# A change to a kernel

A Trainium2 kernel in raw Bass. Each change is traced through the code before it is run; then its result is given, and at the end why.

## The inputs

From the reference program:

~~~python
D_MODEL = 1024
BATCH = 1
SEQ = 512
DEPTH = 2
ATT_HEAD_DIM = 64
ATT_DIM = D_MODEL // 2
ATT_HEADS = ATT_DIM // ATT_HEAD_DIM
Q_BLOCK = 128
CONV_DIM = D_MODEL // 2
CONV_WIDTH = 3
POOL_WINDOWS = (2, 4, 8, 16)
N_POOL_GROUPS = len(POOL_WINDOWS)
POOL_DIM = D_MODEL // 2
POOL_GROUP_DIM = POOL_DIM // N_POOL_GROUPS
N_BRANCHES = 3
BRANCH_DIM = D_MODEL // 2
IN_COLS = 3 * ATT_DIM + 3 * CONV_DIM + POOL_DIM + N_BRANCHES * D_MODEL
PEER_HEADS = 8
N_KEYS = 128
N_EXPERTS = N_KEYS * N_KEYS
PEER_QUERY_DIM = 256
PEER_HALF_DIM = PEER_QUERY_DIM // 2
PEER_TOPK = 16
PEER_TOKEN_CHUNK = 128
PLE_DIM = 256
RMS_EPS = 1e-6
kernel_name = "hybrid_stickbreak_conv_pool_peer"
_drawn_inputs = setup_inputs
def setup_inputs(seed: int = 0) -> dict:
    key = jax.random.key(seed)
    ks = jax.random.split(key, 20)
    def nrm(k, shape, scale):
        return jax.random.normal(k, shape, jnp.float32) * scale
    return {
        "x": nrm(ks[0], (BATCH, SEQ, D_MODEL), 1.0),
        "p": nrm(ks[1], (DEPTH, BATCH, SEQ, PLE_DIM), 1.0),
        "norm_mix": 1.0 + nrm(ks[2], (DEPTH, D_MODEL), 0.02),
        "w_in": nrm(ks[3], (DEPTH, D_MODEL, IN_COLS), D_MODEL ** -0.5),
        "q_norm": 1.0 + nrm(ks[4], (DEPTH, ATT_HEAD_DIM), 0.02),
        "k_norm": 1.0 + nrm(ks[5], (DEPTH, ATT_HEAD_DIM), 0.02),
        "conv_w": nrm(ks[6], (DEPTH, CONV_WIDTH, CONV_DIM), CONV_WIDTH ** -0.5),
        "pool_w": nrm(ks[7], (DEPTH, N_POOL_GROUPS, POOL_GROUP_DIM, POOL_GROUP_DIM), POOL_GROUP_DIM ** -0.5),
        "pool_scale": 1.0 + nrm(ks[8], (DEPTH, POOL_DIM), 0.02),
        "w_branch": nrm(ks[9], (DEPTH, N_BRANCHES, BRANCH_DIM, D_MODEL), BRANCH_DIM ** -0.5),
        "w_out": nrm(ks[10], (DEPTH, D_MODEL, D_MODEL), D_MODEL ** -0.5),
        "norm_ffn": 1.0 + nrm(ks[11], (DEPTH, D_MODEL), 0.02),
        "w_query": nrm(ks[12], (DEPTH, D_MODEL, PEER_HEADS * PEER_QUERY_DIM), D_MODEL ** -0.5),
        "sub_keys": nrm(ks[13], (DEPTH, PEER_HEADS, 2, N_KEYS, PEER_HALF_DIM), PEER_HALF_DIM ** -0.5),
        "expert_u": nrm(ks[14], (DEPTH, N_EXPERTS, D_MODEL), D_MODEL ** -0.5),
        "expert_v": nrm(ks[15], (DEPTH, N_EXPERTS, D_MODEL), PEER_HEADS ** -0.5),
        "norm_ple": 1.0 + nrm(ks[16], (DEPTH, D_MODEL), 0.02),
        "w_ple_gate": nrm(ks[17], (DEPTH, D_MODEL, D_MODEL), D_MODEL ** -0.5),
        "w_ple_proj": nrm(ks[18], (DEPTH, PLE_DIM, D_MODEL), PLE_DIM ** -0.5),
    }
def setup_inputs(seed=0):
    import zlib
    import numpy as np
    out = dict(_drawn_inputs(seed))
    spreads = {}
    factors = {'q_norm': 4.365, 'k_norm': 4.07, 'pool_scale': 2.696, 'norm_ple': 32.829}
    for name, (base, spread) in spreads.items():
        noise = np.random.default_rng([zlib.crc32(name.encode()), seed]).standard_normal(out[name].shape)
        drawn = base * np.exp(spread * noise) if base else spread * noise
        out[name] = __import__('jax').numpy.asarray(drawn.astype(out[name].dtype))
    for name, factor in factors.items():
        out[name] = (out[name] * factor).astype(out[name].dtype)
    return out
~~~

## The kernel

This version passes the check below. Parts that the changes do not touch are left out, as marked.

~~~python
import concourse.bass as bass
from concourse import mybir
from contextlib import ExitStack, contextmanager
P = 128
D, SEQ, DEPTH = 1024, 512, 2
DC = D // P
DH, SCALE_ROOT = 64, 8.0
NBLK = SEQ // P
PAIRS = 4
GROUPS = 4
NB = 3
HP, NK, TOPK = 16, 128, 16
# ... lines 13 to 15 left out
RING, RAW, AHEAD = 8, 4, 4
# ... lines 17 to 25 left out
N_U = N_QRY + HP
N_V = N_U + NK
N_PT = N_V + NK
N_PLE = N_PT + 4
# ... lines 30 to 73 left out
class Steps:
    def __init__(self, eng, sem, passed):
        self.eng, self.sem, self.base, self.k, self.passed = eng, sem, 0, 0, passed
    def link(self, ins, apart=False):
        self.k += 1
        ins.then_inc(self.sem, 1)
        self.eng.wait_ge(self.sem, self.base + self.k)
        if apart:
            self.eng.sem_inc(self.passed, 1)
# ... lines 83 to 90 left out
def trunk_kernel(nc, xT, stream, keys, vec, out):
    f32, f32r, u32 = mybir.dt.float32, mybir.dt.float32r, mybir.dt.uint32
# ... lines 93 to 101 left out
    def sb(name, off, shape, dt=f32):
        return nc.alloc_sbuf_tensor_at(name, shape, dt, offset=off)
    KB = 1024
    o_h, o_c, o_raw, o_ring, o_x = area(16 * KB), area(4 * KB), area(16 * KB), area(64 * KB), area(32 * KB)
    o_r, o_t, o_b = area(32 * KB), area(19 * KB), area(24 * KB)
# ... lines 107 to 113 left out
    tri_r = sb("tri_r", o_c + 1536, [P, P], f32r)
    ones_r = sb("ones_r", o_c + 2048, [P, P], f32r)
# ... lines 116 to 121 left out
    lo = [sb(f"lo{i}", o_ring + 8 * KB * i + 4 * KB, [P, 1024], f32r) for i in range(RING)]
    xh = sb("xh", o_x, [P, DC, SEQ], f32r)
    xl = sb("xl", o_x + 16 * KB, [P, DC, SEQ], f32r)
    brh = sb("brh", o_x, [P, 2, GROUPS, SEQ], f32r)
    brl = sb("brl", o_x + 16 * KB, [P, 2, GROUPS, SEQ], f32r)
    sq = sb("sq", o_t + 39 * KB, [P, 2, SEQ])
    sqs = sb("sqs", o_t + 36 * KB, [P, SEQ])
    rs = [sb("rs_mix", o_t + 16 * KB, [P, SEQ]), sb("rs_ffn", o_t + 36 * KB + 512, [P, SEQ]), sb("rs_ple", o_t + 8 * KB, [P, SEQ])]
    rs2 = sb("rs2", o_t + 12800, [P, SEQ])
    rsT = sb("rsT", o_c + 3776, [P, NBLK])
    xn = [sb(f"xn{c}", o, [P, SEQ]) for c, o in enumerate(
# ... lines 133 to 156 stand in the diff
    ml = sb("ml", o_r + 32 * KB, [P, DC, SEQ], f32r)
    keyhl = sb("keyhl", o_r, [P, HP, 2, NK], f32r)
    qh = sb("qh", o_r + 16 * KB, [P, 2, SEQ], f32r)
    ql = sb("ql", o_r + 20 * KB, [P, 2, SEQ], f32r)
    keyraw = sb("keyraw", o_r + 24 * KB, [P, HP, NK])
    SC = sb("SC", o_t, [P, NBLK, HP, NK])
    tabs = sb("tabs", o_t + 32 * KB, [P, 2, M])
    S2 = sb("S2", o_r, [P, HP, NK])
    eqj = sb("eqj", o_r, [P, PH, TOPK, TOPK])
    cand = sb("cand", o_r + 8 * KB, [P, PH, TOPK, TOPK])
    eqi = sb("eqi", o_r + 8 * KB, [P, PH, TOPK, TOPK])
    cand2 = sb("cand2", o_r, [P, PH, TOPK * TOPK])
    o_s = o_r + 16 * KB
    hv = sb("hv", o_s, [P, HP, TOPK])
    hx = sb("hx", o_s + KB, [P, HP, TOPK], u32)
    hxf = sb("hxf", o_s + 2 * KB, [P, HP, TOPK])
    tv = sb("tv", o_s + 3 * KB, [P, PH, TOPK])
    tx = sb("tx", o_s + 3 * KB + 512, [P, PH, TOPK], u32)
    txa = sb("txa", o_s + 4 * KB, [P, 2, PH, TOPK], u32)
    txf = sb("txf", o_s + 5 * KB, [P, 2, PH, TOPK])
    ex = sb("ex", o_s + 6 * KB, [P, PH, TOPK])
    ssum = sb("ssum", o_t + 38 * KB, [P, 2, PH])
    slot3 = sb("slot3", o_s + 6 * KB + 512, [P, 3, PH, TOPK])
    found = sb("found", o_r + 16 * KB, [P, 2, 2, 4, NK], f32r)
    LB = sb("LB", o_r + 24 * KB, [P, 2, 4, 2, NK], f32r)
    gates = sb("gates", o_t + 35 * KB, [P, 2, M], f32r)
    eo = sb("eo", o_t + 39 * KB, [P, 2, SEQ])
    stage = [sb("stage0", o_t, [P, NK, TB]), sb("stage1", o_r, [P, NK, TB])]
    cell = [sb(f"cell{i}", o_r + 512 * i, [P, PH, TOPK]) for i in range(4)]
    celli = [sb(f"celli{i}", o_r + 2 * KB + 512 * i, [P, PH, TOPK], u32) for i in range(2)]
    tail_h = sb("tail_h", o_t + 36 * KB + 512, [P, SLOTS], u32)
    tail_v = sb("tail_v", o_t + 37 * KB, [P, SLOTS], u32)
    tail_g = sb("tail_g", o_t + 37 * KB + 512, [P, SLOTS])
    ah = sb("ah", o_r, [P, 2, EG, M], f32r)
    al = sb("al", o_r + 12 * KB, [P, 2, EG, M], f32r)
    af = sb("af", o_r + 24 * KB, [P, EG, M])
    gb = sb("gb", o_t, [P, 2, NTB, EG * TB])
    eb = sb("eb", o_t + 12 * KB, [P, 2, EG, M])
# ... lines 195 to 198 left out
    vout = sb("vout", o_r, [P, MT, D])
    ge = sb("ge", o_t + 16 * KB, [P, 2, SEQ])
    pj = sb("pj", o_t + 20 * KB, [P, DC, SEQ])
    ctx = ExitStack()
    with ctx:
        banks = ctx.enter_context(nc.psum_tensor("banks", [P, 8, SEQ], f32))
# ... lines 205 to 210 stand in the diff
        raw_in = [sem(f"raw_in{i}") for i in range(RAW)]
        hi_split = sem("hi_split")
        lo_split = sem("lo_split")
        tile_done = sem("tile_done")
# ... lines 215 to 224 left out
        xn_ready, xh_ready, xl_ready, x_read = sem("xn_ready"), sem("xh_ready"), sem("xl_ready"), sem("x_read")
        rs_ready, rs_turned = sem("rs_ready"), sem("rs_turned")
        gate_scaled, ple_scaled, pj_out = sem("gate_scaled"), sem("ple_scaled"), sem("pj_out")
        ple_added = sem("ple_added")
# ... lines 229 to 237 stand in the diff
        sc_high = sem("sc_high")
        keys_hi, keys_lo, qh_ready, scores_out, sc_ready = sem("keys_hi"), sem("keys_lo"), sem("qh_ready"), sem("scores_out"), sem("sc_ready")
        top_ready, ex_ready, slots_ready, turned, tabs_ready = sem("top_ready"), sem("ex_ready"), sem("slots_ready"), sem("turned"), sem("tabs_ready")
        found_ready = sem("found_ready")
        hot_ready, hot_added, gates_low = sem("hot_ready"), sem("hot_added"), sem("gates_low")
        hot_used = sem("hot_used")
        staged = sem("staged")
        table_out = [sem("table_out0"), sem("table_out1")]
# ... lines 246 to 252 stand in the diff
        def late_bank(m):
            return bank[(1, 0, 7, 3)[m - EARLY_PJ]]
        def apart(eng):
            eng.sem_inc(passed, 1)
# ... lines 257 to 262 left out
        def _(sp):
            def load(n, at):
                for r in range(RAW):
                    sp.wait_ge(lo_split, n + (r + 1))
                    sp.dma_start(raw[r][:, :], stream[bass.ds(at + r, 1), :, :].rearrange("a p n -> (a p) n"))\
                      .then_inc(raw_in[r], 16)
            with sp.Fori(0, DEPTH) as l:
# ... lines 270 to 278 left out
                for z, at in enumerate((1, 3, 5, 6)):
# ... lines 280 to 288 left out
        def _(pool):
            steps = Steps(pool, pool_step, passed)
# ... lines 291 to 297 left out
            for r in (0, DH):
                steps.link(pool.memset(headones[r:r + DH, r:r + DH], 1.0))
# ... lines 300 to 303 left out
            def keep_later(buf, sb_, done):
                d = buf[sb_][:, 0:P]
                pool.affine_select(out=d, in_=d, compare_op=ALU.is_gt, fill=0.0,
                                   base=0, pattern=[[1, P]], channel_multiplier=-1).then_inc(done, 1)
            def gather_squares(o):
                pool.wait_ge(sq_ready, o * DC + 2)
                pool.tensor_tensor(sqs[:, :], sq[:, 0, :], sq[:, 1, :], ALU.add).then_inc(sq_used, 2)
                for c in range(2, DC - 1):
                    pool.wait_ge(sq_ready, o * DC + c + 1)
                    pool.wait_ge(sq_used, 2 + o * DC + c)
                    pool.tensor_tensor(sqs[:, :], sqs[:, :], sq[:, c % 2, :], ALU.add).then_inc(sq_used, 1)
# ... lines 315 to 330 stand in the diff
                    pool.wait_ge(hi_split, n + 1)
                    pool.tensor_tensor(lo[k % RING][:, :], raw[k % RAW][:, :], hi[k % RING][:, :].bitcast(f32),
                                       ALU.subtract).then_inc(lo_split, 1)
# ... lines 334 to 338 left out
                def cells(q):
                    apart(pool)
                    pool.indirect_dma_start(hval[:, q:q + 1], None, early_cells,
                                            bass.IndirectOffsetOnAxis(tail_h[:, q:q + 1], 0)).then_inc(h_in[q // 4 % 2], 16)
                def rows(j):
# ... lines 344 to 346 left out
                    pool.indirect_dma_start(vrow[j % 4][:, :], None, stream_rows,
                                            bass.IndirectOffsetOnAxis(tail_v[:, j:j + 1], 0)).then_inc(vrow_in[j % 4], 16)
                pool.wait_ge(tail_ready, l + 1)
                pool.wait_ge(tile_done, RING + l * T + N_V)
# ... lines 351 to 363 left out
        def _(act):
# ... lines 365 to 371 left out
            def split(l, k, i=0):
                n, turn = number(l, k, i)
                w = width(k)
                act.wait_ge(raw_in[k % RAW], turn * 16 + 16)
                act.wait_ge(tile_done, n + 1)
                act.activation(hi[k % RING][:, 0:w], raw[k % RAW][:, 0:w], ACT.Copy).then_inc(hi_split, 1)
# ... lines 378 to 386 left out
            def round_h(l, k, c):
                gain = vt[:, bass.ds(l * (3 * DC) + C_GAIN + k * DC + c, 1)]
                act.activation(xh[:, c, :], hT[:, c, :], ACT.Copy, scale=gain).then_inc(xh_ready, 1)
# ... lines 390 to 406 left out
            act.activation(tri_r[:, :], negtri[:, :], ACT.Copy).then_inc(signs_ready, 1)
            act.activation(ones_r[:, :], negones[:, :], ACT.Copy).then_inc(signs_ready, 1)
            with act.Fori(0, DEPTH) as l:
                root(l, 0)
                act.wait_ge(scale_ready, l + 1)
                act.activation(rs2[:, :], rs[0][:, :], ACT.Square).then_inc(square_ready, 1)
                with act.Fori(0, PAIRS) as b:
                    s2 = l * (2 * PAIRS) + b * 2
                    act.wait_ge(dve_evac, 4 + l * V_ALL + b * 8 + 1)
                    act.activation(ksq[:, :], qb[:, :], ACT.Square).then_inc(qk_sq, 1)
                    split(l, 4, b)
                    act.wait_ge(qk_ssq, s2 + 1)
                    act.activation(qrs[:, :], bank[2][:, :], ACT.Sqrt, bias=vt[:, C_QEPS:C_QEPS + 1])\
                       .then_inc(qk_root, 1)
                    act.wait_ge(dve_evac, 4 + l * V_ALL + b * 8 + 2)
                    act.activation(ksq[:, :], kb[:, :], ACT.Square).then_inc(qk_sq, 1)
                    split(l, 5, b)
                    act.wait_ge(qk_ssq, s2 + 2)
                    act.activation(ksq[:, :], bank[3][:, :], ACT.Sqrt, scale=1.0 / DH, bias=vt[:, C_EPS:C_EPS + 1])\
# ... lines 426 to 453 stand in the diff
                def squash(j, m):
                    act.wait_ge(gate_scaled, 2 + l * (NB * DC) + j * DC + m + 1)
                    g = G3[:, bass.ds(j, 1), m, :].rearrange("p a t -> p (a t)")
# ... lines 457 to 464 left out
                for c in range(GROUPS):
                    act.wait_ge(x_read, l * X_READ + (NB - 1) * (DC - 1) + c + 1)
                    act.activation(brh[:, 0, c, :], BR[:, 0, c, :], ACT.Copy).then_inc(br_hi, 1)
                squash(NB - 1, DC - 1)
                split(l, N_GATE + DC - 1 + AHEAD, NB - 1)
                for j in range(NB):
                    if j == 1:
                        act.wait_ge(tile_done, RING + l * T + N_BR)
                    if j == 2:
                        act.wait_ge(tile_done, RING + l * T + N_BR + DC // 2)
                    for c in range(GROUPS if j else 0):
                        act.activation(brh[:, j % 2, c, :], BR[:, j, c, :], ACT.Copy).then_inc(br_hi, 1)
# ... lines 477 to 479 left out
                for m in range(DC):
# ... lines 481 to 483 left out
                    act.activation(mh[:, m, :], G3[:, 0, m, :], ACT.Copy).then_inc(mix_hi, 1)
# ... lines 485 to 489 left out
                act.wait_ge(tile_done, RING + l * T + N_QRY)
# ... lines 491 to 493 left out
                act.activation(keyhl[:, :, 0, :], keyraw[:, :, :], ACT.Copy).then_inc(keys_hi, 1)
                def take_scores(l, k):
                    act.wait_ge(scores_out, l * HP + k + 1)
                    for z in range(2):
                        part = bank[score_bank(k) + z][:, :].rearrange("p (c h k) -> p c h k", h=2, k=NK)
                        out = act.activation(SC[:, z * 2:z * 2 + 2, k, :], part[:, :, 0, :], ACT.Copy)
                    out.then_inc(sc_high, 1)
                def round_xn(c):
# ... lines 502 to 504 left out
                    act.activation(xh[:, c, :], xn[c][:, :], ACT.Copy).then_inc(xh_ready, 1)
                for k in range(HP):
# ... lines 507 to 509 left out
                    act.wait_ge(tile_done, RING + l * T + N_QRY + k + 1)
                    act.activation(qh[:, k % 2, :], bank[k % 2][:, :], ACT.Copy).then_inc(qh_ready, 1)
# ... lines 512 to 522 left out
                def dense_gelu(k, row, i=0):
                    e = k - N_U
                    act.wait_ge(tile_done, RING + l * T + i * 8 + k + 1)
# ... lines 526 to 535 left out
                def exponents(c):
                    act.wait_ge(top_ready, l * NBLK + c + 1)
                    act.activation(ex[:, :, :], ex[:, :, :], ACT.Exp, scale=rsT[:, c:c + 1]).then_inc(ex_ready, 1)
# ... lines 539 to 654 left out
        def _(dve):
# ... lines 656 to 660 left out
            dve.sem_inc(pv_taken, 1)
# ... lines 662 to 665 left out
            def split(l, k, i=0):
                n, _ = number(l, k, i)
                w = width(k)
                dve.wait_ge(hi_split, n + 1)
                dve.tensor_tensor(lo[k % RING][:, 0:w], raw[k % RAW][:, 0:w],
                                  hi[k % RING][:, 0:w].bitcast(f32), ALU.subtract).then_inc(lo_split, 1)
            def inverse(l, k):
                dve.wait_ge(root_ready, l * 3 + k + 1)
                ins = dve.reciprocal(rs[k][:, :], rs[k][:, :])
                link(ins)
            def low_h(l, k, c, n):
                gain = vt[:, bass.ds(l * (3 * DC) + C_GAIN + k * DC + c, 1)]
                dve.wait_ge(xh_ready, n + c + 1)
                dve.scalar_tensor_tensor(xl[:, c, :], hT[:, c, :], gain, xh[:, c, :].bitcast(f32),
                                         ALU.mult, ALU.subtract).then_inc(xl_ready, 1)
# ... lines 681 to 690 left out
            with steps.loop(DEPTH, DVE_LAYER) as l:
# ... lines 692 to 695 left out
                with steps.loop(PAIRS, DVE_PAIR) as b:
                    n0 = l * T + b * 8 + RING
                    s1 = l * PAIRS + b
                    def taken(n):
                        dve.wait_ge(dve_evac, 4 + l * V_ALL + b * 8 + n)
                    dve.wait_ge(tile_done, n0 + 1)
                    dve.tensor_tensor(qb[:, :], bank[0][:, :], rs[0][:, :], ALU.mult).then_inc(dve_evac, 1)
                    split(l, 4, b)
                    dve.wait_ge(tile_done, n0 + 2)
                    dve.tensor_tensor(kb[:, :], bank[1][:, :], rs[0][:, :], ALU.mult).then_inc(dve_evac, 1)
                    dve.wait_ge(qk_root, s1 * 2 + 1)
                    link(dve.reciprocal(qrs[:, :], qrs[:, :]))
                    dve.scalar_tensor_tensor(qb[:, :], qb[:, :], vt[:, bass.ds(l + C_QG, 1)], qrs[:, :],
                                             ALU.mult, ALU.mult).then_inc(qk_ready, 1)
                    dve.wait_ge(tile_done, n0 + 3)
                    dve.tensor_tensor(vT[:, :], bank[4][:, :], rs[0][:, :], ALU.mult).then_inc(dve_evac, 1)
                    dve.wait_ge(qk_root, s1 * 2 + 2)
                    link(dve.reciprocal(ksq[:, :], ksq[:, :]))
# ... lines 714 to 739 stand in the diff
                            link(dve.tensor_tensor(pw[:, w + 1, 16:], pw[:, w, 16:], pw[:, w, 16 - (1 << w):16 + SEQ - (1 << w)],
                                                   ALU.add))
                        total = pw[:, bass.ds(b + 1, 1), :].rearrange("p a t -> p (a t)")
                        link(dve.scalar_tensor_tensor(pv[:, :], total[:, 16:], vt[:, bass.ds(b + C_WIN, 1)], pw[:, 0, 16:],
# ... lines 744 to 760 stand in the diff
                    dve.wait_ge(tile_done, n0 + 6)
                    dve.tensor_tensor(uc[:, 2:2 + SEQ], bank[0][:, :], ccb[:, :], ALU.mult).then_inc(dve_evac, 1)
                    taken(6)
                    y = BR[:, 1, bass.ds(b, 1), :].rearrange("p a t -> p (a t)")
# ... lines 765 to 781 stand in the diff
                    dve.wait_ge(tile_done, RING + l * T + N_GATE + j * 8 + m + 1)
                    dve.tensor_tensor(G3[:, bass.ds(j, 1), m, :].rearrange("p a t -> p (a t)"), bank[4 + m % 2][:, :],
                                      rs[0][:, :], ALU.mult).then_inc(gate_scaled, 1)
# ... lines 785 to 788 left out
                def branch_low(j):
                    for c in range(GROUPS):
                        dve.wait_ge(br_hi, (l * NB + j) * GROUPS + c + 1)
                        dve.tensor_tensor(brl[:, j % 2, c, :], BR[:, j, c, :], brh[:, j % 2, c, :].bitcast(f32), ALU.subtract)\
                           .then_inc(br_lo, 1)
                def mixed_low(m):
                    dve.wait_ge(mix_hi, l * DC + m + 1)
                    dve.tensor_tensor(ml[:, m, :], G3[:, 0, m, :], mh[:, m, :].bitcast(f32), ALU.subtract).then_inc(mix_lo, 1)
# ... lines 797 to 803 left out
                for j in range(NB):
                    for m in range(DC):
                        k = j * (DC // 2) + m // 2
                        if m % 2:
                            dve.wait_ge(tile_done, RING + l * T + N_BR + k + 1)
                        else:
                            dve.wait_ge(half_out, l * (NB * DC // 2) + k + 1)
                        dve.tensor_tensor(G3[:, j, m, :], G3[:, j, m, :], bank[m % 2][:, :], ALU.mult).then_inc(dve_evac, 1)
# ... lines 812 to 817 left out
                        if j:
                            dve.wait_ge(dve_evac, 4 + l * V_ALL + V_BR + j * DC + m + 1)
                            add = dve.tensor_tensor(G3[:, 0, m, :], G3[:, 0, m, :], G3[:, j, m, :], ALU.add)
                            if j == 1:
                                link(add)
                            else:
                                add.then_inc(mix_ready, 1)
# ... lines 825 to 827 left out
                for m in range(DC):
                    dve.wait_ge(tile_done, RING + l * T + N_OUT + m + 1)
                    dve.tensor_tensor(hT[:, m, :], hT[:, m, :], bank[m % 2][:, :], ALU.add).then_inc(dve_evac, 1)
# ... lines 831 to 835 left out
                dve.tensor_tensor(keyhl[:, :, 1, :], keyraw[:, :, :], keyhl[:, :, 0, :].bitcast(f32), ALU.subtract).then_inc(keys_lo, 1)
                def low_xn(c):
                    dve.wait_ge(xh_ready, l * (4 * DC) + 2 * DC + c + 1)
                    dve.tensor_tensor(xl[:, c, :], xn[c][:, :], xh[:, c, :].bitcast(f32), ALU.subtract).then_inc(xl_ready, 1)
                def take_scores(k):
                    dve.wait_ge(sc_high, l * HP + k + 1)
                    for z in range(2):
                        part = bank[score_bank(k) + z][:, :].rearrange("p (c h k) -> p c h k", h=2, k=NK)
                        out = dve.tensor_tensor(SC[:, z * 2:z * 2 + 2, k, :], SC[:, z * 2:z * 2 + 2, k, :], part[:, :, 1, :], ALU.add)
                    out.then_inc(sc_ready, 1)
                for k in range(HP):
# ... lines 847 to 859 left out
                    if 3 <= k < 3 + DC:
                        c = k - 3
                        dve.scalar_tensor_tensor(xn[c][:, :], hT[:, c, :], vt[:, bass.ds(l * (3 * DC) + C_GAIN + DC + c, 1)],
                                                 rs[1][:, :], ALU.mult, ALU.mult).then_inc(xn_ready, 1)
# ... lines 864 to 929 left out
                def one_hots(n):
                    u, cut = n % 2, slice(n * 4, n * 4 + 4)
                    dve.wait_ge(hot_used, l * QUADS + (n + 1))
                    two = [P, 2, 4, NK]
# ... lines 934 to 1028 left out
                def add_values(c):
                    dve.wait_ge(turned_back, l * DC + c + 1)
                    dve.tensor_tensor(hT[:, c, :], hT[:, c, :], bank[2 * c % 6 + c // 3 % 2][:, :], ALU.add).then_inc(dve_evac, 1)
# ... lines 1032 to 1055 left out
                for m in range(DC):
# ... lines 1057 to 1059 left out
                    dve.wait_ge(tile_done, RING + l * T + N_PLE + m + 1)
                    dve.tensor_tensor(ge[:, m % 2, :], bank[4 + m % 2][:, :], rs[2][:, :], ALU.mult).then_inc(ple_scaled, 1)
# ... lines 1062 to 1066 left out
                    dve.tensor_tensor(hT[:, m, :], hT[:, m, :], pj[:, m, :], ALU.add).then_inc(ple_added, 1)
# ... lines 1068 to 1074 left out
        def _(pe):
            pe.sem_inc(tile_done, RING)
# ... lines 1077 to 1079 left out
            def three(out_ap, w, mov_h, mov_l, first, last):
                slot, a = w
                for i, (st, mv) in enumerate(((hi, mov_h), (hi, mov_l), (lo, mov_h))):
                    ins = pe.matmul(out_ap, st[slot][:, a:a + P], mv, start=first and i == 0, stop=last and i == 2)
                return ins
            def dense(l, k, out_ap, mov, i=0, after=None, half=None, late=None, signal=False):
                if half != 1:
                    pe.wait_ge(lo_split, RAW + l * T + i * 8 + k + 1)
                for c in range(DC) if half is None else range(half * DC // 2, (half + 1) * DC // 2):
                    if late is not None and c == DC - 1:
                        last_sums(late)
                    if after is not None:
                        pe.wait_ge(after[0], after[1] + c + 1)
                    ins = three(out_ap, (k % RING, c * P), mov[0][:, c, :], mov[1][:, c, :], c == 0, c == DC - 1)
                    if signal and c < DC - 1:
                        ins.then_inc(x_read, 1)
                if half != 0:
                    ins.then_inc(tile_done, 1)
            def last_sums(o):
                pe.wait_ge(sq_used, 2 + o * DC + DC - 1)
                pe.matmul(bank[6][:, :], ones[:, :], sqs[:, :], start=True, stop=False, skip_group_check=True)
                pe.wait_ge(sq_ready, o * DC + DC)
                pe.matmul(bank[6][:, :], ones[:, :], sq[:, 1, :], start=False, stop=True,
                          skip_group_check=True).then_inc(sq_used, 1)
            with pe.Fori(0, DEPTH) as l:
                def pair(b, first):
                    s1 = l * PAIRS + b
                    v0 = l * V_ALL + b * 8
                    def taken(n):
                        pe.wait_ge(dve_evac, v0 + 4 + n)
                    def mix(k, to, half=None):
                        opening = first and k == 0
                        dense(l, k, bank[to][:, :], (xh, xl), b, (xl_ready, l * (4 * DC)) if opening else None, half,
                              late=l * 3 if opening else None)
# ... lines 1114 to 1152 stand in the diff
                    taken(1)
# ... lines 1154 to 1179 stand in the diff
                with pe.Fori(0, NB) as j:
                    for m in range(DC):
                        pe.wait_ge(gate_scaled, l * (NB * DC) + j * DC + m + 1)
                        dense(l, N_GATE + m, bank[4 + m % 2][:, :], (xh, xl), j, signal=m == DC - 1)
                for j in range(NB):
                    for m in range(DC):
# ... lines 1186 to 1189 left out
                        for c in range(GROUPS):
                            if m == 0:
                                pe.wait_ge(br_lo, (l * NB + j) * GROUPS + c + 1)
                            ins = three(bank[m % 2][:, :], (k % RING, (m % 2 * GROUPS + c) * P), brh[:, j % 2, c, :],
                                        brl[:, j % 2, c, :], c == 0, c == GROUPS - 1)
                        ins.then_inc(tile_done if m % 2 else half_out, 1)
# ... lines 1196 to 1198 left out
                def key_scores(k):
# ... lines 1200 to 1204 left out
                    for c in range(NBLK):
                        o = bank[score_bank(k) + c // 2][:, c % 2 * 2 * NK:(c % 2 + 1) * 2 * NK]
                        a, b_ = (t[:, k % 2, c * P:(c + 1) * P] for t in (qh, ql))
                        pe.matmul(o, a, keyhl[:, n, :, :].rearrange("p h k -> p (h k)"), start=True, stop=False,
                                  skip_group_check=True)
                        ins = pe.matmul(o[:, 0:NK], b_, keyhl[:, n, 0, :], start=False, stop=True, skip_group_check=True)
                    ins.then_inc(scores_out, 1)
                for k in range(HP):
# ... lines 1213 to 1217 left out
                    if k == 8:
                        pe.wait_ge(rs_ready, l + 1)
                        for c in range(NBLK):
                            ins = pe.transpose(bank[7][:, c * P:(c + 1) * P], rs[1][:, c * P:(c + 1) * P], ident[:, :])
                        ins.then_inc(rs_turned, 1)
# ... lines 1223 to 1227 left out
                def turn_slots(c):
                    pe.wait_ge(slots_ready, l * MT + c + 1)
                    for z in range(3):
                        ins = pe.transpose(bank[6][:, z * P:(z + 1) * P], slot3[:, z, :, :].rearrange("p h k -> p (h k)"),
                                           ident[:, :])
                    ins.then_inc(turned, 1)
# ... lines 1234 to 1240 left out
                for at, turns in HOT_PARTS:
                    with pe.Fori(0, turns) as i:
                        for k in range(8):
# ... lines 1244 to 1247 left out
                            for c in range(DC):
                                if c % 4 == 0 and c // 4 < len(quads):
# ... lines 1250 to 1252 left out
                                    for q in range(4):
                                        ins = pe.matmul(hot_bank[n % 2][q // 2][:, q % 2 * 2 * NK:(q % 2 + 1) * 2 * NK],
                                                        found[:, n % 2, 1, q, :], LB[:, n % 2, q, :, :].rearrange("p h k -> p (h k)"),
                                                        start=True, stop=True, skip_group_check=True)
                                    ins.then_inc(hot_used, 1)
                                ins = three(bank[4 + k % 2][:, :], ((N_U + e) % RING, c * P), xh[:, c, :], xl[:, c, :],
                                            c == 0, c == DC - 1)
                            ins.then_inc(tile_done, 1)
# ... lines 1261 to 1263 left out
                def values(i, z, first=False, last=False):
                    pe.wait_ge(al_ready, l * NG + i * 2 + z + 1)
                    for k in range(EG):
                        s = N_V + z * EG + k
                        pe.wait_ge(lo_split, RAW + l * T + i * 8 + s + 1)
                        for m in range(MT):
                            if first and k == 0 and m == MT - 1:
                                pe.wait_ge(act_evac, 2 + l * A_ALL + A_U + NK)
                            for n, (a, w) in enumerate(((ah, hi), (ah, lo), (al, hi))):
                                for h in range(2):
                                    ins = pe.matmul(bank[m * 2 + h][:, :], a[:, z, k, m * P:(m + 1) * P],
# ... lines 1275 to 1286 left out
                def project(m):
# ... lines 1288 to 1290 left out
                    for c in range(2):
                        pt, w = (N_PT + c) % RING, (N_PT + 2 + c) % RING
                        ins = three(to[:, :], (w, m * P), hi[pt][:, 0:SEQ], lo[pt][:, 0:SEQ], c == 0, c == 1)
# ... lines 1294 to 1297 left out
                def turn_values(c):
# ... lines 1299 to 1302 left out
                    for m in range(MT + 1):
                        rows = vout[:, m, c * P:(c + 1) * P] if m < MT else acc[:, c * P:(c + 1) * P]
                        ins = pe.transpose(bank[2 * c % 6 + c // 3 % 2][:, m * P:(m + 1) * P], rows, ident[:, :])
# ... lines 1306 to 1321 left out
                for c in range(DC):
# ... lines 1323 to 1326 left out
                    ins = three(bank[4][:, :], (N_PLE % RING, c * P), xh[:, c, :], xl[:, c, :], c == 0, c == DC - 1)
# ... lines 1328 to 1344 left out
def _stream(a, i):
# ... lines 1346 to 1350 left out
    mix = np.stack([q, k, v, pu, cc, cu, cb, pmap], axis=1).reshape(-1, P, 1024)
# ... lines 1352 to 1364 left out
def kernel(**inputs):
# ... lines 1366 to 1385 left out
    ins = {"xT": xT, "stream": stream, "keys": keys, "vec": vec}
# ... lines 1387 to 1393 left out
~~~

## The check

Each version is built for the chip and then run in the instruction-level simulator with its race detector on. The run must end, and the outputs must be finite and agree with the reference within bounds. A version can fail by a data race, a semaphore race, a deadlock, NaN or inf, wrong values, a read of memory that it has not written, or a refusal by the build. The simulator fills memory that was never written with NaN and refuses most reads of bytes that still belong to an earlier tile.

## Change 1, to the kernel above

~~~diff
--- before.py
+++ after.py
@@ -133,24 +133,23 @@
         [o_r + 24 * KB + 2 * KB * c for c in range(4)] + [o_t + 32 * KB, o_t + 34 * KB, o_t + 39 * KB, o_t + 41 * KB])]
     def packed(name, off, dt=f32):
         return [sb(f"{name}{s}", off + 4 * sum(SEQ - z * P for z in range(s)), [P, SEQ - s * P], dt) for s in range(NBLK)]
-    attE, attS, attW = packed("attE", o_r), packed("attS", o_r + 5 * KB), packed("attW", o_r)
-    attSl, attSh = packed("attSl", o_r + 5 * KB, f32r), packed("attSh", o_r + 10 * KB, f32r)
-    first_w = [sb(f"first_w{s}", o, [P, SEQ - s * P]) for s, o in enumerate(
-        (o_r + 21 * KB, o_t + 29 * KB // 2, o_r + 23 * KB, o_t + 18 * KB))]
-    heads_w = [first_w, attW]
+    attS = [packed(f"attS{h}_", o_r + 5 * KB * h) for h in range(2)]
+    attSl = [packed(f"attSl{h}_", o_r + 5 * KB * h, f32r) for h in range(2)]
+    attW = [packed(f"attW{h}_", o_r + 5 * KB * h) for h in range(2)]
+    attSh = [packed(f"attSh{h}_", o_r + (10 + 5 * h) * KB, f32r) for h in range(2)]
+    vT = sb("vT", o_r + 10 * KB, [P, SEQ])
+    qrs = sb("qrs", o_r + 20 * KB, [P, SEQ])
+    ksq = sb("ksq", o_r + 22 * KB, [P, SEQ])
     qb = sb("qb", o_r + 24 * KB, [P, SEQ])
     kb = sb("kb", o_r + 26 * KB, [P, SEQ])
     vb = sb("vb", o_r + 28 * KB, [P, NBLK, P])
-    vT = sb("vT", o_r + 30 * KB, [P, SEQ])
-    qrs = sb("qrs", o_r + 15 * KB, [P, SEQ])
-    ksq = sb("ksq", o_r + 17 * KB, [P, SEQ])
-    ccb = sb("ccb", o_r + 19 * KB, [P, SEQ])
+    ccb = sb("ccb", o_r + 30 * KB, [P, SEQ])
     uc = sb("uc", o_t, [P, 2 + SEQ])
     pw = sb("pw", o_t + 2112, [P, 5, 16 + SEQ])
     pfirst = sb("pfirst", o_t + 2112 + 10560, [P, 16])
-    pv = sb("pv", o_r + 15 * KB, [P, SEQ])
-    ph = sb("ph", o_r + 30 * KB, [P, SEQ], f32r)
-    pl = sb("pl", o_r + 17 * KB, [P, SEQ], f32r)
+    pv = sb("pv", o_r + 20 * KB, [P, SEQ])
+    ph = sb("ph", o_r + 24 * KB, [P, SEQ], f32r)
+    pl = sb("pl", o_r + 22 * KB, [P, SEQ], f32r)
     BR = sb("BR", o_b, [P, NB, GROUPS, SEQ])
     G3 = sb("G3", o_r, [P, NB, DC, SEQ])
     mh = sb("mh", o_r + 16 * KB, [P, DC, SEQ], f32r)
@@ -205,6 +204,8 @@
         bank = [banks[:, i, :] for i in range(8)]
         hot_pair = [banks[:, b:b + 2, :].rearrange("p z (t h k) -> p h k (z t)", h=2, k=NK) for b in (6, 0)]
         hot_bank = [bank[6:8], bank[0:2]]
+        att = [[bank[4], bank[6][:, 0:3 * P], bank[3][:, 0:2 * P], bank[6][:, 3 * P:SEQ]],
+               [bank[5], bank[7][:, 0:3 * P], bank[3][:, 2 * P:SEQ], bank[7][:, 3 * P:SEQ]]]
         def sem(name):
             return ctx.enter_context(nc.semaphore(name))
         x_in, vec_in, keys_in, out_done = [sem(f"x_in{z}") for z in range(4)], sem("vec_in"), sem("keys_in"), sem("out_done")
@@ -229,9 +230,11 @@
         scale_ready, square_ready = sem("scale_ready"), sem("square_ready")
         qk_sq, qk_ssq, qk_root, qk_ready = sem("qk_sq"), sem("qk_ssq"), sem("qk_root"), sem("qk_ready")
         v_turned, v_ready = sem("v_turned"), sem("v_ready")
-        z_ready, abs_ready, ln_ready, sp_ready = sem("z_ready"), sem("abs_ready"), sem("ln_ready"), sem("sp_ready")
-        sp_masked, arg_ready, w_ready, w_masked = sem("sp_masked"), sem("arg_ready"), sem("w_ready"), sem("w_masked")
-        sp_hi, sp_lo, signs_ready = sem("sp_hi"), sem("sp_lo"), sem("signs_ready")
+        def two(name):
+            return [sem(f"{name}{h}") for h in range(2)]
+        z_ready, abs_ready, ln_ready, sp_ready = two("z_ready"), two("abs_ready"), two("ln_ready"), two("sp_ready")
+        sp_masked, arg_ready, w_ready, w_masked = two("sp_masked"), two("arg_ready"), two("w_ready"), two("w_masked")
+        sp_hi, sp_lo, signs_ready = two("sp_hi"), two("sp_lo"), sem("signs_ready")
         pv_ready, pv_taken = sem("pv_ready"), sem("pv_taken")
         pooled, pooled_hi, pooled_lo = sem("pooled"), sem("pooled_hi"), sem("pooled_lo")
         br_hi, br_lo, mix_ready, mix_hi, mix_lo = sem("br_hi"), sem("br_lo"), sem("mix_ready"), sem("mix_hi"), sem("mix_lo")
@@ -246,7 +249,7 @@
         gate_in = [sem("gate_in0"), sem("gate_in1")]
         early_in, early_out = [sem("early_in0"), sem("early_in1")], [sem("early_out0"), sem("early_out1")]
         a_ready, ah_ready, al_ready = sem("a_ready"), sem("ah_ready"), sem("al_ready")
-        exp_ready, dve_step, pool_step = sem("exp_ready"), sem("dve_step"), sem("pool_step")
+        exp_ready, dve_step, pool_step = two("exp_ready"), sem("dve_step"), sem("pool_step")
         block = ctx.enter_context(nc.Block())
         def score_bank(k):
             return 6 if k == HP - 2 else 4 - k % 2 * 2
@@ -315,16 +318,17 @@
             gather_squares(0)
             with pool.Fori(0, DEPTH) as l:
                 with pool.Fori(0, PAIRS) as b:
-                    for z in range(2):
-                        a = l * (8 * PAIRS) + b * 8 + z * 4
+                    a = l * (4 * PAIRS) + b * 4
+                    for h in range(2):
                         for i, s in enumerate(reversed(range(NBLK))):
-                            pool.wait_ge(sp_ready, a + i + 1)
+                            pool.wait_ge(sp_ready[h], a + i + 1)
                             apart(pool)
-                            keep_later(attS, s, sp_masked)
+                            keep_later(attS[h], s, sp_masked[h])
+                    for h in range(2):
                         for i, s in enumerate(reversed(range(NBLK))):
-                            pool.wait_ge(w_ready, a + i + 1)
+                            pool.wait_ge(w_ready[h], a + i + 1)
                             apart(pool)
-                            keep_later(heads_w[z], s, w_masked)
+                            keep_later(attW[h], s, w_masked[h])
                 gather_squares(l * 3 + 1)
                 def split(k, i=0):
                     n = l * T + i * 8 + k
@@ -426,28 +430,39 @@
                        .then_inc(qk_root, 1)
                     act.preload_act_table_set("natural_log_exp_and_others")
                     split(l, 6, b)
-                    for h in range(2):
-                        a = (s2 + h) * 4
+                    a = l * (4 * PAIRS) + b * 4
+                    def decay(h):
                         for i, s in enumerate(reversed(range(NBLK))):
-                            act.wait_ge(abs_ready, a + i + 1)
-                            act.activation(attE[s][:, :], attE[s][:, :], ACT.Exp, scale=-1.0)\
-                               .then_inc(exp_ready, 1)
+                            act.wait_ge(abs_ready[h], a + i + 1)
+                            act.activation(attS[h][s][:, :], attS[h][s][:, :], ACT.Exp, scale=-1.0)\
+                               .then_inc(exp_ready[h], 1)
+                    def logs(h):
                         for i, s in enumerate(reversed(range(NBLK))):
-                            act.wait_ge(exp_ready, a + i + 1)
-                            act.activation(attE[s][:, :], attE[s][:, :], ACT.Ln, bias=1.0)\
-                               .then_inc(ln_ready, 1)
+                            act.wait_ge(exp_ready[h], a + i + 1)
+                            act.activation(attS[h][s][:, :], attS[h][s][:, :], ACT.Ln, bias=1.0)\
+                               .then_inc(ln_ready[h], 1)
+                    def high_sums(h):
                         for i, s in enumerate(reversed(range(NBLK))):
-                            act.wait_ge(sp_masked, a + i + 1)
-                            act.activation(attSh[s][:, :], attS[s][:, :], ACT.Copy).then_inc(sp_hi, 1)
-                        split(l, 7 if h == 0 else 9, b)
-                        if h:
-                            act.wait_ge(pooled, l * PAIRS + b + 1)
-                            act.activation(ph[:, :], pv[:, :], ACT.Copy).then_inc(pooled_hi, 1)
-                        for i, s in enumerate(reversed(range(NBLK))):
-                            act.wait_ge(arg_ready, a + i + 1)
-                            act.activation(heads_w[h][s][:, :], bank[4 + s][:, s * P:SEQ], ACT.Exp)\
-                               .then_inc(w_ready, 1)
-                        split(l, 8 if h == 0 else 10, b)
+                            act.wait_ge(sp_masked[h], a + i + 1)
+                            act.activation(attSh[h][s][:, :], attS[h][s][:, :], ACT.Copy).then_inc(sp_hi[h], 1)
+                    def weights(h):
+                        act.wait_ge(arg_ready[h], l * PAIRS + b + 1)
+                        for s in reversed(range(NBLK)):
+                            act.activation(attW[h][s][:, :], att[h][s], ACT.Exp).then_inc(w_ready[h], 1)
+                    decay(0)
+                    logs(0)
+                    decay(1)
+                    high_sums(0)
+                    logs(1)
+                    high_sums(1)
+                    split(l, 7, b)
+                    weights(0)
+                    split(l, 8, b)
+                    weights(1)
+                    act.wait_ge(pooled, l * PAIRS + b + 1)
+                    act.activation(ph[:, :], pv[:, :], ACT.Copy).then_inc(pooled_hi, 1)
+                    split(l, 9, b)
+                    split(l, 10, b)
                     split(l, 11, b)
                 act.wait_ge(dve_evac, 4 + l * V_ALL + V_BR)
                 apart(act)
@@ -714,26 +729,23 @@
                     dve.scalar_tensor_tensor(kb[:, :], kb[:, :], vt[:, bass.ds(l + C_KG, 1)], ksq[:, :],
                                              ALU.mult, ALU.mult).then_inc(qk_ready, 1)
                     split(l, 5, b)
-                    def softplus(h, meanwhile):
-                        a = s1 * 8 + h * 4
+                    a = s1 * 4
+                    def magnitudes(h):
+                        seen = (1, 2, 3, 4) if h == 0 else (1, 3, 3, 4)
+                        for n, s in zip(seen, reversed(range(NBLK))):
+                            dve.wait_ge(z_ready[h], a + n)
+                            dve.tensor_scalar(attS[h][s][:, :].bitcast(u32), att[h][s].bitcast(u32),
+                                              0x7FFFFFFF, None, ALU.bitwise_and).then_inc(abs_ready[h], 1)
+                    def softplus(h):
                         for i, s in enumerate(reversed(range(NBLK))):
-                            dve.wait_ge(z_ready, a + i + 1)
-                            dve.tensor_scalar(attE[s][:, :].bitcast(u32), bank[4 + s][:, s * P:SEQ].bitcast(u32),
-                                              0x7FFFFFFF, None, ALU.bitwise_and).then_inc(abs_ready, 1)
-                        if meanwhile is not None:
-                            meanwhile()
+                            dve.wait_ge(ln_ready[h], a + i + 1)
+                            dve.scalar_tensor_tensor(attS[h][s][:, :], att[h][s], 0.0,
+                                                     attS[h][s][:, :], ALU.max, ALU.add).then_inc(sp_ready[h], 1)
+                    def low_sums(h):
                         for i, s in enumerate(reversed(range(NBLK))):
-                            dve.wait_ge(ln_ready, a + i + 1)
-                            dve.scalar_tensor_tensor(attS[s][:, :], bank[4 + s][:, s * P:SEQ], 0.0,
-                                                     attE[s][:, :], ALU.max, ALU.add).then_inc(sp_ready, 1)
-                        for i, s in enumerate(reversed(range(NBLK))):
-                            dve.wait_ge(sp_hi, a + i + 1)
-                            dve.tensor_tensor(attSl[s][:, :], attS[s][:, :],
-                                              attSh[s][:, :].bitcast(f32), ALU.subtract).then_inc(sp_lo, 1)
-                    def turn_v():
-                        dve.wait_ge(v_turned, s1 + 1)
-                        dve.tensor_copy(vb[:, :, :].rearrange("p s c -> p (s c)"), bank[2][:, :]).then_inc(v_ready, 1)
-                        split(l, 6, b)
+                            dve.wait_ge(sp_hi[h], a + i + 1)
+                            dve.tensor_tensor(attSl[h][s][:, :], attS[h][s][:, :],
+                                              attSh[h][s][:, :].bitcast(f32), ALU.subtract).then_inc(sp_lo[h], 1)
                     def pool_tokens():
                         taken(4)
                         for w in range(GROUPS):
@@ -744,17 +756,23 @@
                                                       ALU.mult, ALU.subtract))
                         link(dve.tensor_tensor(pfirst[:, :], total[:, 16:32], vt[:, bass.ds(b * 16 + C_CNT, 16)], ALU.mult))
                         dve.tensor_tensor(pv[:, 0:16], pfirst[:, :], pw[:, 0, 16:32], ALU.subtract).then_inc(pooled, 1)
-                    softplus(0, turn_v)
+                    magnitudes(0)
+                    magnitudes(1)
                     dve.wait_ge(tile_done, n0 + 4)
                     dve.tensor_tensor(pw[:, 0, 16:], bank[0][:, :], rs[0][:, :], ALU.mult).then_inc(dve_evac, 1)
-                    split(l, 7, b)
+                    softplus(0)
+                    low_sums(0)
+                    split(l, 6, b)
+                    softplus(1)
+                    dve.wait_ge(v_turned, s1 + 1)
+                    dve.tensor_copy(vb[:, :, :].rearrange("p s c -> p (s c)"), bank[2][:, :]).then_inc(v_ready, 1)
                     dve.wait_ge(tile_done, n0 + 5)
                     dve.wait_ge(square_ready, l + 1)
                     dve.tensor_tensor(ccb[:, :], bank[1][:, :], rs2[:, :], ALU.mult).then_inc(dve_evac, 1)
+                    low_sums(1)
+                    split(l, 7, b)
                     pool_tokens()
                     split(l, 8, b)
-                    softplus(1, None)
-                    split(l, 9, b)
                     dve.wait_ge(pooled_hi, s1 + 1)
                     dve.tensor_tensor(pl[:, :], pv[:, :], ph[:, :].bitcast(f32), ALU.subtract).then_inc(pooled_lo, 1)
                     taken(5)
@@ -765,17 +783,18 @@
                     def tap(j):
                         return vt[:, bass.ds(l * (GROUPS * 3) + b * 3 + (C_CW + j), 1)]
                     link(dve.tensor_scalar(y, uc[:, 0:SEQ], tap(0), None, ALU.mult))
+                    split(l, 9, b)
                     for j in range(1, 3):
                         link(dve.scalar_tensor_tensor(y, uc[:, j:j + SEQ], tap(j), y, ALU.mult, ALU.add))
+                    link(dve.tensor_tensor(y, y, rs[0][:, :], ALU.mult))
+                    dve.wait_ge(pv_ready, s1 + 1)
+                    dve.tensor_copy(BR[:, 0, bass.ds(b, 1), :].rearrange("p a t -> p (a t)"), bank[2][:, :])\
+                       .then_inc(pv_taken, 1)
                     split(l, 10, b)
                     dve.wait_ge(tile_done, n0 + 7)
-                    link(dve.tensor_tensor(y, y, rs[0][:, :], ALU.mult))
                     dve.tensor_tensor(y, bank[1][:, :], y, ALU.mult).then_inc(dve_evac, 1)
-                    dve.wait_ge(pv_ready, s1 + 1)
-                    dve.tensor_copy(BR[:, 0, bass.ds(b, 1), :].rearrange("p a t -> p (a t)"), bank[3][:, :])\
-                       .then_inc(pv_taken, 1)
                     dve.wait_ge(tile_done, n0 + 8)
-                    dve.tensor_scalar(BR[:, 2, bass.ds(b, 1), :].rearrange("p a t -> p (a t)"), bank[2][:, :],
+                    dve.tensor_scalar(BR[:, 2, bass.ds(b, 1), :].rearrange("p a t -> p (a t)"), bank[3][:, :],
                                       vt[:, bass.ds(l * GROUPS + b + C_PS, 1)], None, ALU.mult).then_inc(dve_evac, 1)
                     split(l, 11, b)
                 def scale_gate(j, m):
@@ -1114,39 +1133,38 @@
                     def ssq(z):
                         pe.wait_ge(qk_sq, s1 * 2 + z + 1)
                         pe.matmul(bank[2 + z][:, :], headones[:, :], ksq[:, :], start=True, stop=True).then_inc(qk_ssq, 1)
-                    def scores(h):
+                    def score(h, s, opens):
                         r = h * DH
-                        for s in reversed(range(NBLK)):
-                            pe.matmul(bank[4 + s][:, s * P:SEQ], kb[r:r + DH, s * P:(s + 1) * P], qb[r:r + DH, s * P:SEQ],
-                                      start=True, stop=True, skip_group_check=True).then_inc(z_ready, 1)
+                        pe.matmul(att[h][s], kb[r:r + DH, s * P:(s + 1) * P], qb[r:r + DH, s * P:SEQ],
+                                  start=opens, stop=True, skip_group_check=True).then_inc(z_ready[h], 1)
                     def remain(h):
-                        a = s1 * 8 + h * 4
                         for i, s in enumerate(reversed(range(NBLK))):
-                            pe.wait_ge(sp_lo, a + i + 1)
+                            pe.wait_ge(sp_lo[h], s1 * 4 + i + 1)
                             for j in range(s, NBLK):
                                 for part in (attSh, attSl):
-                                    ins = pe.matmul(bank[4 + s][:, j * P:SEQ], (tri_r if j == s else ones_r)[:, :],
-                                                    part[j][:, :], start=False, stop=True, skip_group_check=True)
-                            ins.then_inc(arg_ready, 1)
+                                    ins = pe.matmul(att[h][s][:, (j - s) * P:], (tri_r if j == s else ones_r)[:, :],
+                                                    part[h][j][:, :], start=False, stop=True, skip_group_check=True)
+                        ins.then_inc(arg_ready[h], 1)
                     def weigh_both():
-                        pe.wait_ge(w_masked, s1 * 8 + 8)
+                        for h in range(2):
+                            pe.wait_ge(w_masked[h], s1 * 4 + 4)
                         for s in range(NBLK):
                             for h in range(2):
                                 r = h * DH
-                                ins = pe.matmul(bank[3][r:r + DH, s * P:SEQ], vb[:, s, r:r + DH], heads_w[h][s][:, :],
+                                ins = pe.matmul(bank[2][r:r + DH, s * P:SEQ], vb[:, s, r:r + DH], attW[h][s][:, :],
                                                 start=s == 0, stop=s == NBLK - 1, skip_group_check=True)
                         return ins
                     taken(-1)
                     mix(0, 0)
                     taken(0)
                     mix(1, 1)
+                    pe.wait_ge(pv_taken, s1 + 1)
                     if not first:
                         ssq(0)
                     mix(2, 4, 0)
                     if first:
                         ssq(0)
                         mix(2, 4, 1)
-                    pe.wait_ge(pv_taken, s1 + 1)
                     ssq(1)
                     if not first:
                         mix(2, 4, 1)
@@ -1154,26 +1172,31 @@
                     mix(3, 0)
                     taken(3)
                     pe.wait_ge(qk_ready, s1 * 2 + 2)
-                    scores(0)
+                    score(0, 3, True)
+                    score(1, 3, True)
+                    score(0, 2, True)
+                    score(1, 1, False)
                     for s in range(NBLK):
                         ins = pe.transpose(bank[2][:, s * P:(s + 1) * P], vT[:, s * P:(s + 1) * P], ident[:, :])
                     ins.then_inc(v_turned, 1)
+                    score(0, 1, False)
+                    pe.wait_ge(z_ready[0], s1 * 4 + 2)
+                    score(1, 2, False)
+                    score(0, 0, True)
+                    score(1, 0, True)
                     mix(4, 1)
                     remain(0)
                     taken(4)
-                    mix(5, 0, 0)
-                    pe.wait_ge(w_ready, s1 * 8 + 4)
-                    scores(1)
-                    mix(5, 0, 1)
+                    mix(5, 0)
+                    remain(1)
                     taken(5)
                     mix(6, 1, 0)
-                    remain(1)
+                    pe.wait_ge(v_ready, s1 + 1)
+                    weigh_both().then_inc(pv_ready, 1)
                     mix(6, 1, 1)
                     pe.wait_ge(pooled_lo, s1 + 1)
                     pe.wait_ge(lo_split, RAW + l * T + b * 8 + 8)
-                    three(bank[2][:, :], (7, 0), ph[:, :], pl[:, :], True, True).then_inc(tile_done, 1)
-                    pe.wait_ge(v_ready, s1 + 1)
-                    weigh_both().then_inc(pv_ready, 1)
+                    three(bank[3][:, :], (7, 0), ph[:, :], pl[:, :], True, True).then_inc(tile_done, 1)
                 pair(0, True)
                 with pe.Fori(1, PAIRS) as b:
                     pair(b, False)
~~~

### Trace

1. Hunks in order.
- SBUF: per-head `attS/attSl/attW[h]` at `o_r+5h` KB, `attSh[h]` at 10 and 15 KB; `vT` 10, `qrs`/`pv` 20, `ksq`/`pl` 22, `ph` 24 (over `qb`), `ccb` 30 KB.
- PSUM: `att[h][s]` packed into banks 4, 5, 6, 7 and 3.
- Semaphores: eleven attention semaphores doubled per head; `arg_ready[h]` now counts 1 per pair.
- Pool: both heads' `attS` masks, then both `attW` masks.
- ACT: `decay/logs/high_sums/weights` interleaved.
- DVE: `magnitudes` with `seen`, `softplus`, `low_sums`; `BR[:,0]` from bank 2, `BR[:,2]` from bank 3.
- PE: `score(h,s,opens)`, `remain`, `weigh_both` into bank 2, pooled `three` into bank 3, `pv_taken` wait moved up.

2. SBUF extents. `packed` spans 4·(512+384+256+128) = 5120 bytes, so the four areas tile 0 to 20 KB. `ccb` ends at 32 KB, the size of `o_r`.

3. Bank map: s=0 in bank 4 (h0) and bank 5 (h1); s=1 in bank 6/7 columns 0:384; s=3 in bank 6/7 columns 384:512; s=2 in bank 3, columns 0:256 (h0) and 256:512 (h1). Widths 512, 384, 256, 128 match `qb[r:r+DH, s*P:SEQ]`.

4. Written-bits. The Trainium skill, "PSUM — Partial Sum Buffer", states that a first matmul clears the bits of the whole bank, and that a later one without the flag overwrites where bits are clear. `score(0,3,True)` clears bank 6 and sets 384:512; `score(0,1,False)` overwrites 0:384. Bank 7 runs alike. `score(0,2,True)` clears bank 3, `score(1,2,False)` overwrites 256:512. All score columns then have set bits, so `remain` with `start=False` accumulates.

5. Row tiles. h0 uses partitions 0:64, h1 64:128. Only bank 3 takes both. `pe.wait_ge(z_ready[0], s1 * 4 + 2)` waits for `score(0,2)`, the second h0 increment, before `score(1,2)`. That pairing is ordered.

6. `z_ready` counts, s1=0, a=0. h0 increments: s=3→1, s=2→2, s=1→3, s=0→4; `seen=(1,2,3,4)` matches. h1 increments: s=3→1, s=1→2, s=2→3, s=0→4; `seen=(1,3,3,4)` gives s=2 at 3, s=1 at 3 (needs 2), s=0 at 4. For s1=7, a=28, the waits are 29 to 32. Every read follows its own producer.

7. Does a read of a shared bank follow every write to that bank? PE order is score(0,3), score(1,3), score(0,2), score(1,1), four transposes, score(0,1), the wait, score(1,2).
- DVE's first read, `att[0][3]` = `bank[6][:, 384:512]`, waits `z_ready[0] >= 1`. `score(0,1,False)` writes `bank[6][:, 0:384]` on all 128 partitions and raises the count to 3. Between them PE has no wait on `abs_ready[0]`; its last waits are `taken(3)` and `qk_ready`, both earlier than `magnitudes(0)` on DVE.
- DVE's second read, `att[0][2]` = `bank[3][:, 0:256]`, waits `z_ready[0] >= 2`. `score(1,2,False)` into `bank[3][:, 256:512]` waits on the same value of the same semaphore and on nothing from DVE.
- The PSUM page states that a TensorE write and a VectorE read on one bank × quadrant collide even at disjoint columns, and advises guarding by bank, not address. Both pairs cover all four quadrants. In the passing code each s owned `bank[4 + s]`, so the sharing is new. Both pairs are unordered from l=0, b=0 onward.
- For h1, `magnitudes(1)` reads bank 7 s=3 after `magnitudes(0)` passed `z_ready[0] >= 4`; the Trainium skill, "TensorE: Matmul & The Clock Gate", states matmuls end in program order, so `score(1,1)` has ended.

8. Later bank sharing.
- `remain(0)` first writes bank 6 after `sp_lo[0] >= 1`. `low_sums(0)` i=0 needs `sp_hi`, `sp_masked`, `sp_ready[0] >= 1`, and is issued after all four `softplus(0)` reads; the semaphore chain proves completion of s=3 only, the rest relies on DVE queue order.
- `remain(0)` s=2 writes `bank[3][:, 0:256]` after `sp_lo[0] >= 2`. `softplus(1)` reads `bank[3][:, 256:512]` after `ln_ready[1] >= 2`, following `low_sums(0)` and `split(l, 6, b)`. No semaphore links the two: a further unordered pair in bank 3.
- `remain(1)` writes bank 3 after `taken(4)` and `sp_lo[1]`; ACT `weights(0)` reads `bank[3][:, 0:256]` after `arg_ready[0]`. `sp_lo[1]` descends from `high_sums(1)`, which precedes `weights(0)`, so nothing orders these either.

9. `vT` under `attSh[0]` (10 to 12 KB is s=0). Transposes read `vT`; ACT writes `attSh[0][0]` after `sp_masked[0] >= 4`, which descends from `z_ready[0] >= 4`, a matmul issued after the transposes. Next trip `vT` is written after `tile_done >= n0+3`, past the previous `remain(0)`.

10. `attW[h]` over `attSl[h]`. `weights(h)` waits `arg_ready[h]`, raised by the last `remain(h)` matmul, so the low parts are read first. The next `magnitudes` write follows new scores, issued after `weigh_both`.

11. `ph` over `qb`. ACT writes `ph` after `weights(1)`, so after all scores. Next `qb` write waits `tile_done >= n0+1` of the next trip, after the pooled `three`. `pv` over `qrs` is written on DVE after `taken(4)`; `pl` over `ksq` follows `pooled_hi`. These hold.

12. Banks 2 and 3 swap. `ssq(0)` into bank 2 follows the moved `pv_taken >= s1+1`, primed by `dve.sem_inc(pv_taken, 1)`. `ssq(1)` into bank 3 follows `taken(0)`, the previous trip's eighth evacuation. `weigh_both` waits `v_ready`. The pooled `three` follows `pooled_lo`, which follows `weights(1)` through `pooled_hi`.

13. Deadlock check, b=0. Pool waits `sp_ready[1]` before `w_ready[0]`; `softplus(1)` needs `logs(1)` and `split(l,6)`, both available. `high_sums(0)` needs `softplus(0)`, which DVE reaches after `tile_done >= n0+4` from `mix(3,0)`, ahead of the scores. `remain(0)` follows `mix(4,1)`, tile 4, already split. `mix(6)` needs split 6; `lo_split` for 7 comes after `low_sums(1)`. ACT `split(l,7)` needs `tile_done >= n+1` with the `RING` priming, long met. Splits stay in order 4 to 11 on both engines. No cycle appears. The semaphore total cannot be formed: declarations are left out.

14. Weighing. Values, counts and SBUF aliases close. The pairs of step 7 are unordered on every schedule and come first: the PE write `score(0,1,False)` against DVE's read of bank 6, then `score(1,2,False)` against the read of bank 3. Step 8 adds more. Whether the detector flags disjoint columns of one bank, the Trainium skill does not say; the check names bank conflicts as races. The forecast is a PSUM bank conflict in the first pair.

Verdict before the run: it fails with a data race (chance of passing: 27 in 100).

### Result

The version failed with a data race.

~~~text
PsumBankConflict: PSUM bank conflict (core 0): DVE READ(banks) and the earlier PE WRITE(banks) both use PSUM bank 6, partitions 0-31, and nothing orders them: the earlier instruction is PE instruction #109 and engine DVE is only synchronized with PE instructions through #101.
Prior Instruction I-10294 :  PE Matmult out=[dt.float32@banks_set+3072:[[4096, 128], [1, 384]]] in=[dt.float32@qb_135_set+128:[[512, 64], [1, 384]], dt.float32@kb_136_set+128:[[512, 64], [1, 128]]] start_tensor_calc=False stop_tensor_calc=True tile_size=(64, 128) tile_position=(0, 0)  update:S[z_ready0]++1
Current Instruction I-6554 : DVE TensorScalarPtr wait:S[z_ready0]>=R[DVE_tmp_6551] out=[dt.uint32@attS0_3_103_set:[[128, 128], [1, 128]]] in=[dt.uint32@banks_set+3456:[[4096, 128], [1, 128]], 2147483647] op0=AluOpType.bitwise_and reverse0=False op1=AluOpType.bypass reverse1=False apply_transpose=False is_tensor_scalar_addr=False is_scalar_tensor_tensor=False is_tensor_tensor_scan=False negate_second_output=False  update:S[abs_ready0]++1
~~~

## Trying a fix

Step 7 found this: `banks_set+3072`, 384 columns, PE #109, is `score(0,1,False)`; `banks_set+3456`, 128 columns, is `magnitudes(0)` reading `att[0][3]`, with PE known only through #101. The patch also orders step 7's second pair and step 8's two in bank 3.

~~~diff
--- before.py
+++ after.py
@@ -732,5 +732,5 @@
                     a = s1 * 4
                     def magnitudes(h):
-                        seen = (1, 2, 3, 4) if h == 0 else (1, 3, 3, 4)
+                        seen = (3, 4, 4, 4) if h == 0 else (1, 3, 3, 4)
                         for n, s in zip(seen, reversed(range(NBLK))):
                             dve.wait_ge(z_ready[h], a + n)
@@ -1141,4 +1141,6 @@
                         for i, s in enumerate(reversed(range(NBLK))):
                             pe.wait_ge(sp_lo[h], s1 * 4 + i + 1)
+                            if s == 2:
+                                pe.wait_ge((sp_ready[1], w_ready[0])[h], s1 * 4 + 2)
                             for j in range(s, NBLK):
                                 for part in (attSh, attSl):
~~~

Count 3 follows `score(0,1)`, and count 4 follows `score(1,2)` in PE order. In `remain`, count 2 of `sp_ready[1]` or `w_ready[0]` is the other head's s=2 read of bank 3. Neither producer needs the matmul that now waits, so no cycle appears. The remaining risk is a further conflict behind this one, in left-out lines or in bank 2 or 3 after their swap. Chance of passing: 83 in 100.

The patched version passed the check.

The run confirms that the reported conflict is gone, on the simulator only, since the patched version was not run on a chip. The patch cures it by added order. The bank 3 waits were not tested alone. For head 0's s=2 read, `z_ready[1] >= a + 3` would also do; the patch waits for `score(0, 0, True)`. It gives up some of the overlap of `magnitudes(0)` with the scores, and of `remain`, from its s=2 on, with the other head's work up to that head's s=2 read.

## Why change 1 failed

The deciding rule is in the Trainium skill, "PSUM — Partial Sum Buffer": two engines on one bank × quadrant at the same time collide even at disjoint columns. In the original kernel each s owned `bank[4 + s]`, and `scores(1)` waited for head 0's `w_ready`, so a read needed only its own producer's count.

On a chip, that page says overlap in time raises status 1004 and corrupts reads; the timing is not run.

The trace in hindsight. Step 7 decided it: its first pair is the one reported. One clause of step 14 is false: the check does not name bank conflicts as races; it lists a data race, and the result counted this conflict as one. The result settles the doubt of step 14: the detector flags disjoint columns of one bank. The bank 3 pairs of steps 7 and 8 were never reported, so no run shows them as faults; the patched version orders them. It leaves step 8's bank 6 ordering through `sp_lo[0]` and DVE queue order as it was, which a simulator pass does not settle for the chip. Step 12's `taken(0)` at b=0 and step 13's `n` rest on left-out lines (the `dve_evac` priming, `number`). The claim that values close is not run for the failing version; the patched version, with the same arithmetic, passed.

To carry over. When a change packs several matmul outputs into one PSUM bank, check that each access by TensorE, VectorE or ScalarE is ordered against every access by another of the three to that bank × quadrant, reads against reads included, not only against those to its own columns.
